# A change to a kernel

A Trainium2 kernel in Tile. Each change is traced through the code before it is run; then its result is given, and at the end why.

## The inputs

From the reference program:

~~~python
D_MODEL = 1024
BATCH = 1
SEQ = 512
DEPTH = 1
GRID_W = 64
HEAD_DIM = 64
N_Q_HEADS = 8
N_KV_HEADS = 2
GQA_GROUP = N_Q_HEADS // N_KV_HEADS
ATTN_W = N_Q_HEADS * HEAD_DIM
KV_W = N_KV_HEADS * HEAD_DIM
Q_BLOCK = 128
ROPE_THETA = 10000.0
SSD_HEAD_DIM = 64
SSD_HEADS = 8
SSD_W = SSD_HEADS * SSD_HEAD_DIM
SSD_GROUPS = 2
HEADS_PER_GROUP = SSD_HEADS // SSD_GROUPS
D_STATE = 64
D_CONV = 7
CONV_CH = SSD_W + 2 * SSD_GROUPS * D_STATE
CHUNK = 128
SPLIT_SIZES = (ATTN_W, KV_W, KV_W, SSD_W, CONV_CH, 2 * SSD_HEADS, 2 * D_MODEL)
IN_PROJ = sum(SPLIT_SIZES)
N_EXPERT_GROUPS = 4
EXPERTS_PER_GROUP = 4
N_EXPERTS = N_EXPERT_GROUPS * EXPERTS_PER_GROUP
TOP_K_IN_GROUP = 2
D_EXPERT = 512
EPS = 1e-6
kernel_name = "hybrid_gqa_ssd_hiermoe_block"
_drawn_inputs = setup_inputs
def setup_inputs(seed: int = 0) -> dict:
    key = jax.random.key(seed)
    ks = jax.random.split(key, 24)
    f32 = jnp.float32
    L = DEPTH
    def nrm(k, shape, fan_in):
        return jax.random.normal(k, shape, f32) * (fan_in ** -0.5)
    def gain(k, shape):
        return 1.0 + 0.02 * jax.random.normal(k, shape, f32)
    dt0 = jnp.exp(jax.random.uniform(ks[9], (L, 2, SSD_HEADS), f32, math.log(1e-3), math.log(1e-1)))
    dt_bias = dt0 + jnp.log(-jnp.expm1(-dt0))
    return {
        "x": jax.random.normal(ks[0], (BATCH, SEQ, D_MODEL), f32),
        "norm_mix_w": gain(ks[1], (L, D_MODEL)),
        "w_in": nrm(ks[2], (L, D_MODEL, IN_PROJ), D_MODEL),
        "b_gate": 0.02 * jax.random.normal(ks[3], (L, 2 * D_MODEL), f32),
        "q_norm_w": gain(ks[4], (L, HEAD_DIM)),
        "k_norm_w": gain(ks[5], (L, HEAD_DIM)),
        "w_attn_o": nrm(ks[6], (L, ATTN_W, D_MODEL), ATTN_W),
        "conv_w": nrm(ks[7], (L, D_CONV, CONV_CH), D_CONV),
        "conv_b": 0.02 * jax.random.normal(ks[8], (L, CONV_CH), f32),
        "dt_bias": dt_bias,
        "a_log": jnp.log(jax.random.uniform(ks[10], (L, 2, SSD_HEADS), f32, 1.0, 16.0)),
        "d_skip": 1.0 + 0.1 * jax.random.normal(ks[11], (L, SSD_HEADS), f32),
        "ssd_norm_w": gain(ks[12], (L, SSD_W)),
        "w_ssd_o": nrm(ks[13], (L, SSD_W, D_MODEL), SSD_W),
        "w_out": nrm(ks[14], (L, D_MODEL, D_MODEL), D_MODEL),
        "norm_ffn_w": gain(ks[15], (L, D_MODEL)),
        "w_router_group": nrm(ks[16], (L, D_MODEL, N_EXPERT_GROUPS), D_MODEL),
        "b_router_group": 0.01 * jax.random.normal(ks[17], (L, N_EXPERT_GROUPS), f32),
        "w_router_expert": nrm(ks[18], (L, D_MODEL, N_EXPERTS), D_MODEL),
        "b_router_expert": 0.01 * jax.random.normal(ks[19], (L, N_EXPERTS), f32),
        "w1": nrm(ks[20], (L, N_EXPERTS, D_MODEL, D_EXPERT), D_MODEL),
        "w3": nrm(ks[21], (L, N_EXPERTS, D_MODEL, D_EXPERT), D_MODEL),
        "w2": nrm(ks[22], (L, N_EXPERTS, D_EXPERT, D_MODEL), D_EXPERT),
    }
def setup_inputs(seed=0):
    import zlib
    import numpy as np
    out = dict(_drawn_inputs(seed))
    spreads = {}
    factors = {'b_gate': 4.849,
     'q_norm_w': 8.0,
     'k_norm_w': 8.0,
     'norm_ffn_w': 2.86,
     'b_router_group': 4.088,
     'b_router_expert': 8.0}
    for name, (base, spread) in spreads.items():
        noise = np.random.default_rng([zlib.crc32(name.encode()), seed]).standard_normal(out[name].shape)
        drawn = base * np.exp(spread * noise) if base else spread * noise
        out[name] = __import__('jax').numpy.asarray(drawn.astype(out[name].dtype))
    for name, factor in factors.items():
        out[name] = (out[name] * factor).astype(out[name].dtype)
    return out
~~~

## The kernel

This version passes the check below. Parts that the changes do not touch are left out, as marked.

~~~python
import math
from contextlib import ExitStack
import numpy as np
import concourse.bass as bass
import concourse.tile as tile
from concourse import mybir
from concourse._compat import with_exitstack
F32 = mybir.dt.float32
F32R = mybir.dt.float32r
BF16 = mybir.dt.bfloat16
I32 = mybir.dt.int32
AF = mybir.ActivationFunctionType
# ... lines 13 to 15 left out
P = 128
S = 512
D = 1024
NT = S // P
KD = D // P
NH = 8
HD = 64
NE = 16
DE = 512
EPS = 1e-6
C_ID, C_TF, C_TB, C_TS, C_IO = 0, 128, 256, 384, 512
C_TOK = 640
C_TC = 644
# ... lines 29 to 36 stand in the diff
R_CW, R_CB, R_BG, R_SN, R_N = 32, 74, 80, 96, 100
def constants():
    c = np.zeros((P, C_N), np.float32)
    p = np.arange(P)
    c[:, C_ID:C_ID + P] = np.eye(P)
    c[:, C_TF:C_TF + P] = p[:, None] <= p[None, :]
    c[:, C_TB:C_TB + P] = p[:, None] >= p[None, :]
    c[:, C_TS:C_TS + P] = p[:, None] < p[None, :]
# ... lines 45 to 49 left out
    tok = np.arange(S)
# ... lines 51 to 56 left out
    c[:, C_COS:C_COS + 256] = cos.reshape(NT, P, HD).transpose(1, 0, 2).reshape(P, 256)
    c[:, C_SIN:C_SIN + 256] = sin.reshape(NT, P, HD).transpose(1, 0, 2).reshape(P, 256)
    return c
@with_exitstack
def tile_block(ctx: ExitStack, tc: tile.TileContext, x, norm_mix_w, w_in, b_gate, q_norm_w, k_norm_w,
               w_attn_o, conv_w, conv_b, dt_bias, a_log, d_skip, ssd_norm_w, w_ssd_o, w_out,
               norm_ffn_w, w_router_group, b_router_group, w_router_expert, b_router_expert,
               w1, w3, w2, consts, out):
    nc = tc.nc
    V, A, T, G = nc.vector, nc.scalar, nc.tensor, nc.gpsimd
    x, out = x[0], out[0]
    ctx.enter_context(tc.manual_schedule(engines={nc.sync.engine}))
    cp = ctx.enter_context(tc.tile_pool(name="cp", bufs=1))
# ... lines 70 to 94 stand in the diff
            V.tensor_tensor(a, y, y, op=ALU.mult)
            V.scalar_tensor_tensor(a, a, -0.5, v, op0=ALU.mult, op1=ALU.mult)
            V.scalar_tensor_tensor(y, a, 1.5, y, op0=ALU.add, op1=ALU.mult)
# ... lines 98 to 106 stand in the diff
    def piece(k, n, nm, parts):
        raw = rawp.tile([P, 1024], F32, tag="raw", name=nm + "_r")[:, :k * n].rearrange("p (k n) -> p k n", k=k)
        for (a, b, s) in parts:
            nc.sync.dma_start(raw[:, :, a:b], s)
        return wsplit(raw, k, n, nm)
    def mm3(ps, lh, ll, rh, rl, first, last):
# ... lines 113 to 127 stand in the diff
    iota = cst[:, C_IO:C_IO + P]
    identr = cp.tile([P, P], F32R, name="identr")
    V.tensor_copy(identr, ident)
    ones = cp.tile([P, P], F32, name="ones")
    G.memset(ones, 1.0)
    rows = cp.tile([P, P], F32, name="rows")
    G.memset(rows, 0.0)
    dsk = cp.tile([4, 2], F32, name="dsk")
# ... lines 136 to 140 left out
    V.tensor_copy(rows[0:4, :].rearrange("p (h q) -> p h q", h=2), dsk.unsqueeze(2).to_broadcast([4, 2, 64]))
    pc = cp.tile([P, R_N], F32, name="pc")
    prm = cp.tile([P, 180], F32, name="prm")
    for a, b, s in ((0, 16, dt_bias), (16, 32, a_log), (32, 96, q_norm_w), (96, 160, k_norm_w),
                    (160, 164, b_router_group), (164, 180, b_router_expert)):
        s = s[0] if len(s.shape) == 2 else s[0].rearrange("a b -> (a b)")
        G.dma_start(prm[:, a:b], s.partition_broadcast(P))
# ... lines 148 to 155 stand in the diff
        v = tiny.tile([P, 1], F32, tag="vv", name=nm + "_v")
        V.tensor_scalar(v, ss, 1.0 / D, EPS, op0=ALU.mult, op1=ALU.add)
        r = tiny.tile([P, 1], F32, tag="rr", name=nm + "_rs")
        rsqrt(r, v, 1, nm)
        V.scalar_tensor_tensor(h, xt, r, wrow, op0=ALU.mult, op1=ALU.mult)
    pst = bank("tp", "pst")
# ... lines 162 to 168 stand in the diff
            for j in range(4):
                T.transpose(pt[:, j * P:(j + 1) * P], h[:, (kb * 4 + j) * P:(kb * 4 + j + 1) * P], ident)
            split(hTh[kb][:, :, t * P:(t + 1) * P], hTl[kb][:, :, t * P:(t + 1) * P],
                  pt.rearrange("p (k s) -> p k s", k=4))
    w_in_v = w_in[0].rearrange("(k p) f -> p k f", p=P)
    def proj_chan(c0, nm, evac):
        banks = [bank("mm", "%s_b%d" % (nm, j)) for j in range(2)]
        for kh in range(2):
            wh, wl = piece(4, 256, "%s_w%d" % (nm, kh), [(0, 256, w_in_v[:, kh * 4:kh * 4 + 4, c0:c0 + 256])])
            for j in range(2):
                for k in range(4):
                    mm3(banks[j], wh[:, k, j * P:(j + 1) * P], wl[:, k, j * P:(j + 1) * P],
                        hTh[kh][:, k, :], hTl[kh][:, k, :], kh + k == 0, kh + k == 4)
        for j in range(2):
            evac(j, banks[j])
    def proj_tok(cols, n, kn, nm, evac, banks_):
        for k0, k1 in zip(kn[:-1], kn[1:]):
            wh, wl = piece(k1 - k0, n, "%s_w%d" % (nm, k0),
                           [(a, b, w_in_v[:, k0:k1, c0:c0 + b - a]) for a, b, c0 in cols])
            for t in range(NT):
                for kk in range(k0, k1):
                    ts_ = slice(t * P, (t + 1) * P)
                    mm3(banks_[t], hTh[kk // 4][:, kk % 4, ts_], hTl[kk // 4][:, kk % 4, ts_],
# ... lines 192 to 205 stand in the diff
            A.activation(xc(m), u_[:, 0:S], AF.Identity,
                         scale=pc[:, R_CW + m:R_CW + m + 1], bias=pc[:, R_CB + m:R_CB + m + 1])
            for q in range(1, 7):
                i = R_CW + q * 6 + m
# ... lines 210 to 224 stand in the diff
    dt, da, An, wend, etot = [t64(n).rearrange("p (c d h) -> p c d h", c=NT, d=2)
                              for n in ("dt", "da", "An", "wend", "etot")]
# ... lines 227 to 233 stand in the diff
    V.reciprocal(r, r)
    V.tensor_tensor(s_, u, r, op=ALU.mult)
    V.tensor_tensor(z_, s_, s_, op=ALU.mult)
    V.tensor_scalar(pl, z_, 1.0 / 17, None, op0=ALU.mult)
    for n in (15, 13, 11, 9, 7, 5, 3):
        V.scalar_tensor_tensor(pl, pl, 1.0 / n, z_, op0=ALU.add, op1=ALU.mult)
    V.scalar_tensor_tensor(pl, pl, 1.0, s_, op0=ALU.add, op1=ALU.mult)
    V.tensor_scalar(u, dr2, 0.0, None, op0=ALU.max)
    V.scalar_tensor_tensor(fl(dt), pl, 2.0, u, op0=ALU.mult, op1=ALU.add)
    aexp = t64("aexp", 16)
    A.activation(aexp, prm[:, 16:32], AF.Exp)
    V.scalar_tensor_tensor(da.rearrange("p c d h -> p c (d h)"), dt.rearrange("p c d h -> p c (d h)"), -1.0,
                           aexp.unsqueeze(1).to_broadcast([P, NT, 16]), op0=ALU.mult, op1=ALU.mult)
    pa = bank("sc", "pa")
# ... lines 248 to 251 left out
        V.tensor_copy(An[:, :, d, :], pa[:, d * 32:(d + 1) * 32].rearrange("p (c h) -> p c h", h=8))
    A.activation(fl(etot), pa[:, 64:128], AF.Exp)
    V.tensor_tensor(fl(wend), pa[:, 64:128], fl(An), op=ALU.subtract)
    A.activation(wend, wend, AF.Exp)
    V.tensor_tensor(wend, wend, dt, op=ALU.mult)
    pat = bank("sc", "pat")
    T.transpose(pat[:64, :P], fl(An), ident)
# ... lines 259 to 267 stand in the diff
    pt = bank("tp", "pbt")
# ... lines 269 to 282 stand in the diff
        for g in range(2):
            st = bank("sc", "st%d_%d" % (c, g))
            for d in range(2):
                T.matmul(st[d * 64:(d + 1) * 64, :256], lhsT=B_tok[:, c, g * 64:(g + 1) * 64],
                         rhs=xw[:, d, g * 4:g * 4 + 4, :].rearrange("p h q -> p (h q)"), start=True, stop=True)
            A.activation(St[:, c, g * 256:(g + 1) * 256], st[:, :256], AF.Copy)
    V.memset(Sa[0:64, 0, :], 0.0)
    V.memset(Sa[64:128, 3, :], 0.0)
    for lo_, cur, nxt in ((0, 0, 1), (64, 3, 2), (0, 1, 2), (64, 2, 1), (0, 2, 3), (64, 1, 0)):
        sl = slice(lo_, lo_ + 64)
        d = lo_ // 64
        if (d == 0 and cur == 0) or (d == 1 and cur == 3):
            V.tensor_copy(Sa[sl, nxt, :], St[sl, cur, :])
        else:
            V.tensor_tensor(Sa[sl, nxt, :].rearrange("p (h q) -> p h q", q=64),
# ... lines 298 to 313 stand in the diff
            gs_ = slice(g * 64, (g + 1) * 64)
            cs = slice(c * P, (c + 1) * P)
            pcb = bank("sc", "pcb" + un)
            T.matmul(pcb[:, :P], lhsT=BC[gs_, 0, cs], rhs=BC[gs_, 1, cs], start=True, stop=True)
# ... lines 318 to 324 stand in the diff
                                 bias=An[:, c, d, g * 4 + hh:g * 4 + hh + 1])
            A.activation(seg, seg, AF.Exp, scale=-1.0)
            for d in range(2):
                for hh in range(4):
# ... lines 329 to 337 stand in the diff
            for hh in range(4):
                h = g * 4 + hh
                o = py[(h % 2) * 64:(h % 2) * 64 + 64, (h // 2) * P:(h // 2 + 1) * P]
                T.matmul(o, lhsT=x_tok[:, c, h * 64:(h + 1) * 64], rhs=M[:, hh, :], start=True, stop=False)
                T.matmul(o, lhsT=Sa[:, c, h * 64:(h + 1) * 64], rhs=E2[:, hh, :], start=False, stop=True)
# ... lines 343 to 373 stand in the diff
        wv = w_.rearrange("p (a b c) -> p a b c", a=2, b=2)
        wo = wsw[:, j, :].rearrange("p (a b c) -> p a b c", a=2, b=2)
# ... lines 376 to 394 stand in the diff
            src = qv[:, a:a + n, :].rearrange("p h (e b c) -> p h e b c", e=2, b=2)
            dst = t1.rearrange("p (h e b c) -> p h e b c", e=2, b=2, c=16)[:, a:a + n]
            wsv = ws[:, j, t, :].rearrange("p (e b c) -> p e b c", e=2, b=2)
            for b in range(2):
                for e in range(2):
                    V.tensor_tensor(dst[:, :, e, b, :], src[:, :, e, 1 - b, :],
                                    wsv[:, e, b, :].unsqueeze(1).to_broadcast([P, n, 16]), op=ALU.mult)
            V.tensor_tensor(qv[:, a:a + n, :], qv[:, a:a + n, :],
                            wc[:, j, t, :].unsqueeze(1).to_broadcast([P, n, HD]), op=ALU.mult)
        V.tensor_tensor(qkr[t], qkr[t], t1, op=ALU.add)
    ksh = b4("ksh", F32R, "p (g s) -> p g s", g=2)
    ksl = b4("ksl", F32R, "p (g s) -> p g s", g=2)
    def pair_split(dst, src):
        A.activation(dst[:, :, 0, :], src, AF.Copy)
        V.tensor_tensor(dst[:, :, 1, :], src, dst[:, :, 0, :].bitcast(F32), op=ALU.subtract)
    def head_t(tiles, j, nm):
        pt = psp.tile([P, 512], F32R, tag="tp", name=nm)
# ... lines 412 to 415 left out
    for t in range(NT):
        k_ = b2("kd%d" % t, F32R, "p (g j a d) -> p g j a d", g=2, j=2, a=2)
        src = qkr[t][:, 512:640].rearrange("p (g d) -> p g d", g=2)
        for a_ in range(2):
            A.activation(k_[:, :, 0, a_, :], src, AF.Copy)
        for a_ in range(2):
            V.tensor_tensor(k_[:, :, 1, a_, :], src, k_[:, :, 0, 0, :].bitcast(F32), op=ALU.subtract)
        kd.append(k_.rearrange("p g j a d -> p (g j) a d"))
# ... lines 424 to 431 stand in the diff
        if h % 4 == 0:
            qd = []
            for t in range(NT):
                q_ = b2("qd%d_%d" % (h, t), F32R, "p (h a d) -> p h a d", h=4, a=2)
                pair_split(q_, qkr[t][:, h * HD:(h + 4) * HD].rearrange("p (h d) -> p h d", d=HD))
# ... lines 437 to 443 stand in the diff
            for q2 in range(2):
                qt = 2 * qh + q2
                un = "%d_%d" % (h, qt)
                sc = bank("sc", "sc" + un)
                ql = qs[:, qt * P:(qt + 1) * P]
                T.matmul(sc, lhsT=ql, rhs=ksh[:, kv, :], start=True, stop=False)
                T.matmul(sc, lhsT=ql, rhs=ksl[:, kv, :], start=False, stop=True)
                nm = tiny.tile([P, 1], F32, tag="nm", name="nm" + un)
                V.tensor_reduce(nm, sc, axis=AX.X, op=ALU.max, negate=True)
                pr_ = b2("pr" + un)
                sm = tiny.tile([P, 1], F32, tag="sm", name="sm" + un)
                A.activation(pr_, sc, AF.Exp, bias=nm, accum_out=sm)
                V.reciprocal(sm, sm)
                if NORM_ACT:
                    A.activation(pr_, pr_, AF.Copy, scale=sm)
                else:
                    V.tensor_scalar(pr_, pr_, sm, None, op0=ALU.mult)
                pt = bank("tp", "ppt" + un)
# ... lines 462 to 465 left out
            for kt in range(NT):
                o = po[:, qh * 256:(qh + 1) * 256]
                T.matmul(o, lhsT=v_s[:, kt, kv, :], rhs=PTh[:, kt, :], start=(kt == 0), stop=False)
                T.matmul(o, lhsT=v_s[:, kt, kv, :], rhs=PTl[:, kt, :], start=False, stop=(kt == NT - 1))
        hb = (h % 2) * 64
        if h % 2 == 0:
            ar = b2("ar%d" % h)
        tm = b2("tm%d" % h)[0:64, :]
        A.activation(tm, po[64:128, :], AF.Copy)
# ... lines 475 to 481 stand in the diff
            A.activation(gat[m // 4][:, m % 4, :], bk, AF.Identity, bias=pc[:, R_BG + m:R_BG + m + 1])
# ... lines 483 to 490 stand in the diff
        wah, wal = piece(4, 256, "wa%d" % b, [(0, 256, wa_v[:, :, b * 256:(b + 1) * 256])])
        wsh, wsl = piece(4, 256, "wo%d" % b, [(0, 256, wo_v[:, :, b * 256:(b + 1) * 256])])
        for j in range(2):
            m = 2 * b + j
            js = slice(j * P, (j + 1) * P)
            pA = bank("mm", "pA%d" % m)
            for k in range(4):
                mm3(pA, wah[:, k, js], wal[:, k, js], attT_h[:, k, :], attT_l[:, k, :], k == 0, k == 3)
            pS = bank("mm", "pS%d" % m)
            for k in range(4):
                mm3(pS, wsh[:, k, js], wsl[:, k, js], ssdT_h[:, k, :], ssdT_l[:, k, :], k == 0, k == 3)
            ga, gs = gat[m // 4][:, m % 4, :], gat[2 + m // 4][:, m % 4, :]
            V.tensor_tensor(ga, ga, pA, op=ALU.mult)
# ... lines 504 to 509 stand in the diff
    mk = cp.tile([P, NT, NE], F32, name="mk")
    mkb = cp.tile([P, NT, NE], BF16, name="mkb")
    cw = cp.tile([P, NT, NE], F32, name="cw")
    rev = cp.tile([P, 4], F32, name="rev")
    V.tensor_scalar(rev, iota[:, 0:4], -1.0, 4.0, op0=ALU.mult, op1=ALU.add)
    onb = cp.tile([P, P], BF16, name="onb")
    tsb = cp.tile([P, P], BF16, name="tsb")
    V.memset(onb, 1.0)
    V.tensor_copy(tsb, cst[:, C_TS:C_TS + P])
    def first_max(val, tg, nm):
        mx = tiny.tile([P, 1], F32, tag=tg + "mx", name=nm + "mx")
        V.reduce_max(mx, val, axis=AX.X)
        o = tiny.tile([P, 4], F32, tag=tg + "oh", name=nm + "oh")
        V.scalar_tensor_tensor(o, val, mx, rev, op0=ALU.is_equal, op1=ALU.mult)
        bst = tiny.tile([P, 1], F32, tag=tg + "bst", name=nm + "bst")
        V.reduce_max(bst, o, axis=AX.X)
        V.tensor_scalar(o, o, bst, None, op0=ALU.is_equal)
        return mx, o
    def softmax4(val, tg, nm):
        nmx = tiny.tile([P, 1], F32, tag=tg + "nmx", name=nm + "nmx")
        V.tensor_reduce(nmx, val, axis=AX.X, op=ALU.max, negate=True)
        e = tiny.tile([P, 4], F32, tag=tg + "e", name=nm + "e")
        sm = tiny.tile([P, 1], F32, tag=tg + "sm", name=nm + "sm")
        A.activation(e, val, AF.Exp, bias=nmx, accum_out=sm)
        V.reciprocal(sm, sm)
# ... lines 535 to 542 stand in the diff
                T.transpose(pt[:, j * P:(j + 1) * P], h2[:, (kb * 4 + j) * P:(kb * 4 + j + 1) * P], ident)
            split(hh_[:, kb * 4:kb * 4 + 4, :], hl_[:, kb * 4:kb * 4 + 4, :], pt.rearrange("p (k s) -> p k s", k=4))
        pl_ = bank("sc", "plg%d" % t)
        for k in range(KD):
            mm3(pl_[:20, :P], wr_h[:, k, :], wr_l[:, k, :], hh_[:, k, :], hl_[:, k, :], k == 0, k == KD - 1)
        lgT = tiny.tile([20, P], F32, tag="lgT", name="lgT%d" % t)
        V.tensor_copy(lgT, pl_[:20, :P])
        plt_ = bank("sc", "plt%d" % t)
        T.transpose(plt_[:, :20], lgT, ident[:20, :20])
        lg = tiny.tile([P, 20], F32, tag="lg", name="lg%d" % t)
# ... lines 553 to 555 left out
        fp = tiny.tile([P, 4, 4], F32, tag="fp", name="fp%d" % t)
        V.tensor_tensor(fp, lg[:, 4:20].rearrange("p (g k) -> p g k", g=4),
                        go.unsqueeze(2).to_broadcast([P, 4, 4]), op=ALU.mult)
        fs = tiny.tile([P, 4], F32, tag="fs", name="fs%d" % t)
# ... lines 560 to 562 left out
        p2 = tiny.tile([P, 4], F32, tag="p2", name="p2%d" % t)
        V.scalar_tensor_tensor(p2, o1, -2.0, pf, op0=ALU.mult, op1=ALU.add)
        _, o2 = first_max(p2, "b", "b%d" % t)
        V.tensor_tensor(o1, o1, o2, op=ALU.add)
        gb = go.unsqueeze(2).to_broadcast([P, 4, 4])
        V.tensor_tensor(mk[:, t, :].rearrange("p (g k) -> p g k", g=4), gb,
                        o1.unsqueeze(1).to_broadcast([P, 4, 4]), op=ALU.mult)
        V.tensor_copy(mkb[:, t, :], mk[:, t, :])
        wi = tiny.tile([P, 4], F32, tag="wi", name="wi%d" % t)
        wsum = tiny.tile([P, 1], F32, tag="wsum", name="wsum%d" % t)
        V.tensor_tensor(wi, pf, o1, op=ALU.mult)
        V.reduce_sum(wsum, wi, axis=AX.X)
        V.reciprocal(wsum, wsum)
# ... lines 576 to 585 stand in the diff
        return piece(2, 512, "wt%d_%d" % (nh, kq), [(0, 512, wv[:, kq * 2:kq * 2 + 2, nh * 512:(nh + 1) * 512])])
    def wout_mm(bk, t, kq, w):
        for k in range(2):
            kk = kq * 2 + k
            ts_ = slice(t * P, (t + 1) * P)
            mm3(bk, mTh[kk // 4][:, kk % 4, ts_], mTl[kk // 4][:, kk % 4, ts_], w[0][:, k, :], w[1][:, k, :],
                kk == 0, kk == KD - 1)
    def x2_add(t, nh, bk):
        xs = x2h[t // 2][:, t % 2, nh * 512:(nh + 1) * 512]
        V.tensor_tensor(xs, xs, bk, op=ALU.add)
    pos = [bank("mm", "px0_%d" % t) for t in range(NT)]
# ... lines 597 to 599 left out
            wout_mm(pos[t], t, kq, w)
    for t in range(NT):
        x2_add(t, 0, pos[t])
    wl4 = [wout_piece(1, kq) for kq in range(4)]
    for t in range(NT):
        bk = bank("mm", "px1_%d" % t)
        for kq in range(4):
# ... lines 607 to 613 stand in the diff
        route(t, h2)
    pp = bank("sc", "pp")
    for t in range(NT):
        o = pp[:, t * NE:(t + 1) * NE]
        for t2 in range(t):
            T.matmul(o, lhsT=onb, rhs=mkb[:, t2, :], start=(t2 == 0), stop=False)
        T.matmul(o, lhsT=tsb, rhs=mkb[:, t, :], start=(t == 0), stop=True)
    for t in range(NT):
        T.matmul(pp[:, 64:64 + NE], lhsT=onb, rhs=mkb[:, t, :], start=(t == 0), stop=(t == NT - 1))
    cnt = cp.tile([P, NE], F32, name="cnt")
    V.tensor_copy(cnt, pp[:, 64:64 + NE])
    slot = cp.tile([P, NT, NE], F32, name="slot")
    df = cp.tile([P, NT, NE], F32, name="df")
    for t in range(NT):
        V.scalar_tensor_tensor(slot[:, t, :], cnt, cst[:, C_TOK + t:C_TOK + t + 1], pp[:, t * NE:(t + 1) * NE],
                               op0=ALU.add, op1=ALU.subtract)
    V.tensor_tensor(df, pp[:, 0:64].rearrange("p (t e) -> p t e", t=NT), slot, op=ALU.subtract)
    V.tensor_tensor(df, df, mk, op=ALU.mult)
    V.tensor_tensor(slot, slot, df, op=ALU.add)
    rc = cp.tile([P, NT, NE, 5], BF16, name="rc")
    V.tensor_copy(rc[:, :, :, 0:2],
                  cst[:, C_TC:C_TC + 8].rearrange("p (t j) -> p t j", j=2).unsqueeze(2).to_broadcast([P, NT, NE, 2]))
    V.tensor_copy(rc[:, :, :, 2], cw)
    V.tensor_tensor(df, cw, rc[:, :, :, 2], op=ALU.subtract)
# ... lines 638 to 653 stand in the diff
        ix, c = slots(sl_cols, rhs_cols, nm)
        g = b4("g" + nm)
# ... lines 656 to 662 stand in the diff
        ix, c, g = st
        hh_ = b4("hh" + nm, F32R, "p (k s) -> p k s", k=KD)
        hl_ = b4("hl" + nm, F32R, "p (k s) -> p k s", k=KD)
        for kb in range(2):
            pt = bank("tp", "pg%s_%d" % (nm, kb))
            for j in range(4):
                T.transpose(pt[:, j * P:(j + 1) * P], g[:, (kb * 4 + j) * P:(kb * 4 + j + 1) * P], ident)
            split(hh_[:, kb * 4:kb * 4 + 4, :], hl_[:, kb * 4:kb * 4 + 4, :], pt.rearrange("p (k s) -> p k s", k=4))
        pb = []
        for w, wn in ((w1s, "u"), (w3s, "v")):
            p_ = bank("mm", "p%s%s" % (wn, nm))
            for q in range(2):
                raw = raw8(w[:, q * 4:q * 4 + 4, :], 4, 512, "%s%s_%d" % (wn, nm, q))
                for q2 in range(2):
                    wh, wl = wsplit(raw[:, q2 * 2:q2 * 2 + 2, :], 2, 512, "%s%s_%d%d" % (wn, nm, q, q2))
                    for k in range(2):
                        kk = q * 4 + q2 * 2 + k
                        mm3(p_, hh_[:, kk, :], hl_[:, kk, :], wh[:, k, :], wl[:, k, :], kk == 0, kk == KD - 1)
            pb.append(p_)
        sl = b2("sl" + nm)
        A.activation(sl, pb[0], AF.Silu)
        V.tensor_tensor(sl, sl, pb[1], op=ALU.mult)
        return ix, c, sl
    def stage2(st, w2s, nm, small):
        ix, c, sl = st
        gh = b2("gh" + nm, F32R, "p (k s) -> p k s", k=4)
        gl = b2("gl" + nm, F32R, "p (k s) -> p k s", k=4)
        pt = bank("tp", "pq" + nm)
# ... lines 691 to 693 left out
        py = [bank("sc", "y%d%s" % (n, nm)) for n in range(2)]
        for k in range(4):
            if small:
                wh, wl = piece(1, D, "w%s_%d" % (nm, k), [(0, D, w2s[:, k:k + 1, :])])
            else:
                if k % 2 == 0:
                    raw = raw8(w2s[:, k:k + 2, :], 2, D, "w%s_%d" % (nm, k))
                wh, wl = wsplit(raw[:, k % 2:k % 2 + 1, :], 1, D, "w%s_%d" % (nm, k))
            for n in range(2):
                ns = slice(n * 512, (n + 1) * 512)
                mm3(py[n], gh[:, k, :], gl[:, k, :], wh[:, 0, ns], wl[:, 0, ns], k == 0, k == 3)
        y = b4("ys" + nm)
        for n in range(2):
            A.activation(y[:, n * 512:(n + 1) * 512], py[n], AF.Copy, scale=c)
        G.indirect_dma_start(out, bass.IndirectOffsetOnAxis(ap=ix[:, 0:1], axis=0), y, None, compute_op=ALU.add)
# ... lines 709 to 722 left out
    nxi = cp.tile([P, NE + 1], I32, name="nxi")
    nxf = cp.tile([P, NE + 1], F32, name="nxf")
# ... lines 725 to 729 left out
    tab = cp.tile([P, NE, 2 * NT], F32, name="tab")
# ... lines 731 to 733 left out
    cur = cp.tile([P, 2 * NT], F32, name="cur")
    rcx = cp.tile([P, NT, 5], BF16, name="rcx")
    dfx = cp.tile([P, NT], F32, name="dfx")
    tot = nc.values_load(nxi[0:1, NE:NE + 1], min_val=0, max_val=48)
    with tc.If(tot > 0):
        with tc.For_i(0, NE) as e:
            nx_e = nc.values_load(nxi[0:1, bass.ds(e, 1)], min_val=0, max_val=3)
            with tc.If(nx_e > 0):
# ... lines 742 to 744 left out
                V.tensor_tensor(dfx, cur[:, NT:], rcx[:, :, 2], op=ALU.subtract)
                V.tensor_copy(rcx[:, :, 3], dfx)
                V.tensor_tensor(dfx, dfx, rcx[:, :, 3], op=ALU.subtract)
                V.tensor_copy(rcx[:, :, 4], dfx)
                with tc.For_i(0, nx_e):
                    V.tensor_scalar(cur[:, 0:NT], cur[:, 0:NT], -128.0, None, op0=ALU.add)
                    st = stage0(lambda t: cur[:, t:t + 1], lambda t: rcx[:, t, :], "x")
# ... lines 752 to 757 stand in the diff
def kernel(**inputs):
    import concourse.bacc as bacc
    from concourse.bass_utils import run_bass_kernel_spmd
    nc = bacc.Bacc("TRN2", target_bir_lowering=False, num_devices=1)
    arrays, args = {}, []
    vals = {n: np.ascontiguousarray(inputs[n]) for n in _INS}
    vals["consts"] = constants()
    for name, a in vals.items():
        arrays["in_%s_dram" % name] = a
        args.append(nc.dram_tensor("in_%s_dram" % name, a.shape, mybir.dt.from_np(a.dtype), kind="ExternalInput").ap())
    args.append(nc.dram_tensor("out_0_dram", (1, S, D), F32, kind="ExternalOutput").ap())
# ... lines 769 to 772 left out
~~~

## The check

Each version is built for the chip and then run in the instruction-level simulator with its race detector on. The run must end, and the outputs must be finite and agree with the reference within bounds. A version can fail by a data race, a semaphore race, a deadlock, NaN or inf, wrong values, a read of memory that it has not written, or a refusal by the build. The simulator fills memory that was never written with NaN and refuses most reads of bytes that still belong to an earlier tile. Tile gives a tile its slot at its first write; tiles of one tag take their slots in the order in which the code first writes them, while other ready work may be reordered; a deadlock over slots is found when the kernel is built.

## Change 1, to the kernel above

~~~diff
--- before.py
+++ after.py
@@ -29,8 +29,9 @@
 C_COS = 652
 C_SIN = C_COS + 256
 C_N = C_SIN + 256
-NB_RAW, NB_WHL = 4, 2
-NB8, NB4, NB2, NBUP = 12, 6, 8, 2
+NB_RAW, NB_WHL = 3, 2
+NA8, NA4, NA2 = 5, 6, 9
+NE8, NB4, NB2 = 8, 9, 6
 HP = 100000
 NORM_ACT = True
 GORD = (0, 1, 2, 3, 4, 5, 6, 7)
@@ -70,25 +71,27 @@
     tiny = ctx.enter_context(tc.tile_pool(name="tiny", bufs=2))
     rawp = ctx.enter_context(tc.tile_pool(name="rawp", bufs=NB_RAW))
     whl = ctx.enter_context(tc.tile_pool(name="whl", bufs=NB_WHL))
-    sb = ctx.enter_context(tc.tile_pool(name="sb", bufs=1))
     psp = ctx.enter_context(tc.tile_pool(name="psp", bufs=2, space=PSUM))
     h2_d = tc.dram_tile([S, D], F32, name="h2_d")
     at_d = tc.dram_tile([64, P], F32, name="at_d")
     tab_d = tc.dram_tile([NE, P, 2 * NT], F32, name="tab_d")
     def bank(tag, nm):
-        return psp.tile([P, 512], F32, tag=tag, name=nm, bufs=4 if tag == "mm" else 2)
-    def slot_tile(tag, cols, bufs, dt, nm, pat=None, **kw):
-        t_ = sb.tile([P, cols], dt, tag=tag, name=nm, bufs=bufs)
-        return t_.rearrange(pat, **kw) if pat else t_
-    def b8(nm, dt=F32, pat="p (k s) -> p k s", **kw):
-        return slot_tile("b8", 2048, NB8, dt, nm, pat, **(kw or dict(k=4)))
-    def b4(nm, dt=F32, pat=None, **kw):
-        return slot_tile("b4", 1024, NB4, dt, nm, pat, **kw)
-    def b2(nm, dt=F32, pat=None, **kw):
-        return slot_tile("b2", 512, NB2, dt, nm, pat, **kw)
-    def rsqrt(y, v, n, nm):
-        t = tiny.tile([P, n], I32, tag="rq_t%d" % n, name=nm + "_t") if n < 512 else b2(nm + "_t", I32)
-        a = tiny.tile([P, n], F32, tag="rq_a%d" % n, name=nm + "_a") if n < 512 else b2(nm + "_a")
+        return psp.tile([P, 512], F32, tag=tag, name=nm, bufs={"mm": 3, "ac": 1}.get(tag, 2))
+    def pool(name, side=None):
+        st = ExitStack()
+        p = st.enter_context(tc.tile_pool(name=name, bufs=1, side=side, reuse_waits="tile"))
+        return p, st
+    def alloc(pl_, tag, kb, bufs):
+        def f(nm, dt=F32, pat=None, **kw):
+            t_ = pl_.tile([P, kb * 256], dt, tag=tag, name=nm, bufs=bufs)
+            return t_.rearrange(pat, **kw) if pat else t_
+        return f
+    def rsqrt(y, v, n, nm, tmp=None):
+        if tmp is None:
+            t = tiny.tile([P, n], I32, tag="rq_t%d" % n, name=nm + "_t")
+            a = tiny.tile([P, n], F32, tag="rq_a%d" % n, name=nm + "_a")
+        else:
+            t, a = tmp
         V.tensor_scalar(t, v.bitcast(I32), 1, None, op0=ALU.logical_shift_right)
         V.tensor_scalar(y.bitcast(I32), t, -1, 0x5F3759DF, op0=ALU.mult, op1=ALU.add)
         for _ in range(3):
@@ -98,9 +101,12 @@
     def split(hi, lo, src):
         A.activation(hi, src, AF.Copy)
         V.tensor_tensor(lo, src, hi.bitcast(F32), op=ALU.subtract)
+    wpools, wcount = [whl], [0]
     def wsplit(raw, k, n, nm):
-        hi = whl.tile([P, 1024], F32R, tag="hi", name=nm + "_h")[:, :k * n].rearrange("p (k n) -> p k n", k=k)
-        lo = whl.tile([P, 1024], F32R, tag="lo", name=nm + "_l")[:, :k * n].rearrange("p (k n) -> p k n", k=k)
+        wp = wpools[wcount[0] % len(wpools)]
+        wcount[0] += 1
+        hi = wp.tile([P, 1024], F32R, tag="hi", name=nm + "_h")[:, :k * n].rearrange("p (k n) -> p k n", k=k)
+        lo = wp.tile([P, 1024], F32R, tag="lo", name=nm + "_l")[:, :k * n].rearrange("p (k n) -> p k n", k=k)
         with tc.high_priority(HP):
             split(hi, lo, raw)
         return hi, lo
@@ -113,15 +119,21 @@
         T.matmul(ps, lhsT=lh, rhs=rh, start=first, stop=False)
         T.matmul(ps, lhsT=lh, rhs=rl, start=False, stop=False)
         T.matmul(ps, lhsT=ll, rhs=rh, start=False, stop=last)
+    gp, gp_x = pool("gp")
+    g8 = alloc(gp, "g8", 8, 4)
+    qp, qp_x = pool("qp")
+    hp, hp_x = pool("hp", "right")
+    h8 = alloc(hp, "h8", 8, 4)
+    ap0, ap0_x = pool("ap0")
     xts = []
     for t in range(NT):
-        xt = b4("xt%d" % t)
+        xt = ap0.tile([P, D], F32, tag="xt", name="xt%d" % t, bufs=4)
         nc.sync.dma_start(xt, x[t * P:(t + 1) * P, :])
         xts.append(xt)
-    nmw = b4("nmw")
+    nmw = ap0.tile([P, D], F32, tag="nmw", name="nmw")
     nc.scalar.dma_start(nmw, norm_mix_w[0].partition_broadcast(P))
-    cst = cp.tile([P, C_N], F32, name="cst")
-    nc.scalar.dma_start(cst, consts)
+    cst = cp.tile([P, C_COS], F32, name="cst")
+    nc.scalar.dma_start(cst, consts[:, 0:C_COS])
     ident = cst[:, C_ID:C_ID + P]
     trif = cst[:, C_TF:C_TF + P]
     trib = cst[:, C_TB:C_TB + P]
@@ -148,8 +160,9 @@
     wr = cp.tile([P, KD, 20], F32, name="wr")
     G.dma_start(wr[:, :, 0:4], w_router_group[0].rearrange("(k p) f -> p k f", p=P))
     G.dma_start(wr[:, :, 4:20], w_router_expert[0].rearrange("(k p) f -> p k f", p=P))
-    hTh = [b8("hTh%d" % i, F32R) for i in range(2)]
-    hTl = [b8("hTl%d" % i, F32R) for i in range(2)]
+    K4 = "p (k s) -> p k s"
+    hTh = [h8("hTh%d" % i, F32R, K4, k=4) for i in range(2)]
+    hTl = [h8("hTl%d" % i, F32R, K4, k=4) for i in range(2)]
     def norm_tile(xt, wrow, h, nm):
         ss = tiny.tile([P, 1], F32, tag="ss", name=nm + "_ss")
         A.activation(h, xt, AF.Square, accum_out=ss)
@@ -162,7 +175,7 @@
     T.transpose(pst[:, :P], rows, ident)
     V.tensor_copy(pc, pst[:, :R_N])
     for t in range(NT):
-        h = b4("h%d" % t)
+        h = ap0.tile([P, D], F32, tag="h", name="h%d" % t, bufs=2)
         norm_tile(xts[t], nmw, h, "n%d" % t)
         for kb in range(2):
             pt = bank("tp", "ptx%d_%d" % (t, kb))
@@ -192,14 +205,22 @@
                         wh[:, kk - k0, :], wl[:, kk - k0, :], kk == 0, kk == KD - 1)
         for t in range(NT):
             evac(t, banks_[t])
-    xT = b8("xT")
-    BC = b4("BC", pat="p (k s) -> p k s", k=2)
+    ap0_x.close()
+    ap1, ap1_x = pool("ap1")
+    a8 = alloc(ap1, "a8", 8, NA8)
+    a4 = alloc(ap1, "a4", 4, NA4)
+    def a2(nm, dt=F32, pat=None, **kw):
+        t_ = ap1.tile([P, 520], dt, tag="a2", name=nm, bufs=NA2)[:, 0:512]
+        return t_.rearrange(pat, **kw) if pat else t_
+    b2, b4 = a2, a4
+    xT = a8("xT", F32, K4, k=4)
+    BC = a4("BC", F32, "p (k s) -> p k s", k=2)
     def xc(m):
         return xT[:, m, :] if m < 4 else BC[:, m - 4, :]
     for b in (2, 0, 1):
         def ev(j, bk, b=b):
             m = 2 * b + j
-            u_ = sb.tile([P, S + 6], F32, tag="up", name="up%d" % m, bufs=NBUP)
+            u_ = ap1.tile([P, 520], F32, tag="a2", name="up%d" % m, bufs=NA2)
             V.memset(u_[:, 0:3], 0.0)
             V.memset(u_[:, S + 3:S + 6], 0.0)
             A.activation(u_[:, 3:S + 3], bk, AF.Copy)
@@ -210,15 +231,15 @@
                 V.scalar_tensor_tensor(xc(m), u_[:, q:q + S], pc[:, i:i + 1], xc(m), op0=ALU.mult, op1=ALU.add)
             A.activation(xc(m), xc(m), AF.Silu)
         proj_chan(1280 + 256 * b, "xbc%d" % b, ev)
-    qkr = [sb.tile([P, 640], F32, tag="qk", name="qk%d" % t, bufs=4) for t in range(NT)]
-    v_s = b4("v_s", F32R, "p (t g d) -> p t g d", t=NT, g=2)
+    qkr = [qp.tile([P, 640], F32, tag="qk", name="qk%d" % t, bufs=4) for t in range(NT)]
+    v_s = qp.tile([P, NT, 2, P], F32R, tag="v_s", name="v_s")
     dtr = cp.tile([P, NT, 16], F32, name="dtr")
     def ev_kv(t, bk):
         A.activation(qkr[t][:, 512:640], bk[:, 0:128], AF.Copy)
         vv = bk[:, 128:256].rearrange("p (g d) -> p g d", g=2)
         split(v_s[:, t, :, 0:64], v_s[:, t, :, 64:128], vv)
         V.tensor_tensor(dtr[:, t, :], bk[:, 256:272], prm[:, 0:16], op=ALU.add)
-    kvb = [bank("mm", "kv_b%d" % t)[:, :272] for t in range(NT)]
+    kvb = [bank("mm" if t < 3 else "ac", "kv_b%d" % t)[:, :272] for t in range(NT)]
     proj_tok([(0, 256, 512), (256, 272, 2048)], 272, (0, 3, 6, 8), "kv", ev_kv, kvb)
     def t64(nm, f=NT * 16):
         return cp.tile([P, f], F32, name=nm)
@@ -227,7 +248,8 @@
     def fl(ap):
         return ap.rearrange("p c d h -> p (c d h)")
     dr2 = dtr.rearrange("p c d -> p (c d)")
-    u, r, s_, z_, pl = t64("sf_u"), t64("sf_r"), t64("sf_s"), t64("sf_z"), t64("sf_p")
+    sf = a2("sf")
+    u, r, s_, z_, pl = [sf[:, i * 64:(i + 1) * 64] for i in range(5)]
     V.scalar_tensor_tensor(u, dr2, -1.0, dr2, op0=ALU.mult, op1=ALU.min)
     A.activation(u, u, AF.Exp)
     V.tensor_scalar(r, u, 2.0, None, op0=ALU.add)
@@ -259,9 +281,9 @@
     at_s = cp.tile([64, P], F32, name="at_s")
     V.tensor_copy(at_s, pat[:64, :P])
     G.dma_start(at_d, at_s)
-    x_tok = b8("x_tok", pat="p (c f) -> p c f", c=NT)
-    B_tok = b2("B_tok", pat="p (c n) -> p c n", c=NT)
-    Cd = b4("Cd", pat="p (g s) -> p g s", g=2)
+    x_tok = a8("x_tok", F32, K4, k=4)
+    B_tok = a2("B_tok", F32, "p (c n) -> p c n", c=NT)
+    Cd = a4("Cd", F32, "p (g s) -> p g s", g=2)
     for g in range(2):
         for hf in range(2):
             A.activation(Cd[hf * 64:(hf + 1) * 64, g, :], BC[g * 64:(g + 1) * 64, 1, :], AF.Copy)
@@ -269,14 +291,14 @@
     for c in range(NT):
         T.transpose(pt[:, c * P:(c + 1) * P], BC[:, 0, c * P:(c + 1) * P], ident)
     A.activation(B_tok.rearrange("p c n -> p (c n)"), pt, AF.Copy)
-    St = b8("St")
-    Sa = b8("Sa")
+    St = a8("St", F32, K4, k=4)
+    Sa = a8("Sa", F32, K4, k=4)
     for c in range(NT):
         pt = bank("tp", "pxt%d" % c)
         for m in range(4):
             T.transpose(pt[:, m * P:(m + 1) * P], xT[:, m, c * P:(c + 1) * P], ident)
         A.activation(x_tok[:, c, :], pt, AF.Copy)
-        xw = b4("xw%d" % c, pat="p (d h q) -> p d h q", d=2, h=8)
+        xw = a4("xw%d" % c, F32, "p (d h q) -> p d h q", d=2, h=8)
         for d in range(2):
             V.tensor_tensor(xw[:, d], x_tok[:, c, :].rearrange("p (h q) -> p h q", q=64),
                             wend[:, c, d, :].unsqueeze(2).to_broadcast([P, 8, 64]), op=ALU.mult)
@@ -298,16 +320,12 @@
                             Sa[sl, cur, :].rearrange("p (h q) -> p h q", q=64),
                             etot[sl, cur, d, :].unsqueeze(2).to_broadcast([64, 8, 64]), op=ALU.mult)
             V.tensor_tensor(Sa[sl, nxt, :], Sa[sl, nxt, :], St[sl, cur, :], op=ALU.add)
-    def ev_q(t, bk):
-        A.activation(qkr[t][:, 0:512], bk, AF.Copy)
-    qb = [bank("mm", "q_b%d" % t) for t in range(NT)]
-    proj_tok([(0, 512, 0)], 512, (0, 2, 4, 6, 8), "q", ev_q, qb)
     yT = St
     for c in range(NT):
-        Ab = b8("Ab%d" % c, pat="p (d h i) -> p d h i", d=2, h=8)
+        Ab = a8("Ab%d" % c, F32, "p (d h i) -> p d h i", d=2, h=8)
         G.dma_start(Ab.rearrange("p d h i -> p (d h i)"),
                     at_d[c * 16:(c + 1) * 16, :].rearrange("r i -> (r i)").partition_broadcast(P))
-        py = bank("mm", "py%d" % c)
+        py = bank("ac", "py%d" % c)
         for g in range(2):
             hs = slice(g * 4, g * 4 + 4)
             un = "%d_%d" % (c, g)
@@ -318,7 +336,7 @@
             cbm = tiny.tile([P, 2, P], F32, tag="cbm", name="cbm" + un)
             V.tensor_tensor(cbm[:, 0, :], pcb[:, :P], trif, op=ALU.mult)
             V.tensor_tensor(cbm[:, 1, :], pcb[:, :P], trib, op=ALU.mult)
-            seg = b4("seg" + un, pat="p (d h i) -> p d h i", d=2, h=4)
+            seg = a4("seg" + un, F32, "p (d h i) -> p d h i", d=2, h=4)
             for d in range(2):
                 for hh in range(4):
                     A.activation(seg[:, d, hh, :], Ab[:, d, g * 4 + hh, :], AF.Relu, scale=-1.0,
@@ -329,9 +347,9 @@
                     V.scalar_tensor_tensor(seg[:, d, hh, :], seg[:, d, hh, :],
                                            dt[:, c, d, g * 4 + hh:g * 4 + hh + 1], cbm[:, d, :],
                                            op0=ALU.mult, op1=ALU.mult)
-            M = b2("M" + un, pat="p (h i) -> p h i", h=4)
+            M = a2("M" + un, F32, "p (h i) -> p h i", h=4)
             V.tensor_tensor(M, seg[:, 0], seg[:, 1], op=ALU.add)
-            E2 = b2("E2" + un, pat="p (h i) -> p h i", h=4)
+            E2 = a2("E2" + un, F32, "p (h i) -> p h i", h=4)
             A.activation(E2[0:64], Ab[0:64, 0, hs, :], AF.Exp)
             A.activation(E2[64:128], Ab[64:128, 1, hs, :], AF.Exp)
             V.tensor_tensor(E2, E2, Cd[:, g, cs].unsqueeze(1).to_broadcast([P, 4, P]), op=ALU.mult)
@@ -343,31 +361,38 @@
         for m in range(4):
             V.scalar_tensor_tensor(yT[:, m, cs], xT[:, m, cs], pc[:, m:m + 1], py[:, m * P:(m + 1) * P],
                                    op0=ALU.mult, op1=ALU.add)
+    def ev_q(t, bk):
+        A.activation(qkr[t][:, 0:512], bk, AF.Copy)
+    qb = [bank("mm" if t < 3 else "ac", "q_b%d" % t) for t in range(NT)]
+    proj_tok([(0, 512, 0)], 512, (0, 2, 4, 6, 8), "q", ev_q, qb)
+    zs = g8("zs", F32, K4, k=4)
     for b in range(2):
         def ev_z(j, bk, b=b):
-            zt = b2("z%d" % (2 * b + j))
-            A.activation(zt, bk, AF.Silu)
-            V.tensor_tensor(yT[:, 2 * b + j, :], yT[:, 2 * b + j, :], zt, op=ALU.mult)
+            A.activation(zs[:, 2 * b + j, :], bk, AF.Copy)
         proj_chan(768 + 256 * b, "z%d" % b, ev_z)
-    pr = bank("mm", "pr")
+    A.activation(zs, zs, AF.Silu)
+    V.tensor_tensor(yT, yT, zs, op=ALU.mult)
+    pr = bank("ac", "pr")
     for m in range(4):
-        sq = b2("ysq%d" % m)
+        sq = a2("ysq%d" % m)
         A.activation(sq, yT[:, m, :], AF.Square)
         T.matmul(pr, lhsT=ones, rhs=sq, start=(m == 0), stop=(m == 3))
-    vv = b2("nv")
+    vv = a2("nv")
     V.tensor_scalar(vv, pr, 1.0 / 512, EPS, op0=ALU.mult, op1=ALU.add)
-    rr = b2("nr")
-    rsqrt(rr, vv, S, "rsy")
-    ssdT_h = b8("ssdT_h", F32R)
-    ssdT_l = b8("ssdT_l", F32R)
+    rr = a2("nr")
+    rsqrt(rr, vv, S, "rsy", (a2("rsy_t", I32), a2("rsy_a")))
+    ssdT_h = a8("ssdT_h", F32R, K4, k=4)
+    ssdT_l = a8("ssdT_l", F32R, K4, k=4)
     for m in range(4):
         V.tensor_tensor(yT[:, m, :], yT[:, m, :], rr, op=ALU.mult)
         sw = pc[:, R_SN + m:R_SN + m + 1]
         A.activation(ssdT_h[:, m, :], yT[:, m, :], AF.Copy, scale=sw)
         V.scalar_tensor_tensor(ssdT_l[:, m, :], yT[:, m, :], sw, ssdT_h[:, m, :].bitcast(F32),
                                op0=ALU.mult, op1=ALU.subtract)
-    wc = b2("wc", pat="p (j t d) -> p j t d", j=2, t=NT)
-    ws = b2("ws", pat="p (j t d) -> p j t d", j=2, t=NT)
+    cs_t = b4("cs_t")[:, 0:512]
+    nc.scalar.dma_start(cs_t, consts[:, C_COS:C_COS + 512])
+    wc = b2("wc", F32, "p (j t d) -> p j t d", j=2, t=NT)
+    ws = b2("ws", F32, "p (j t d) -> p j t d", j=2, t=NT)
     wsw = cp.tile([P, 2, HD], F32, name="wsw")
     for j in range(2):
         w_ = prm[:, 32 + 64 * j:96 + 64 * j]
@@ -376,19 +401,19 @@
         for b in range(2):
             V.tensor_copy(wo[:, :, b, :], wv[:, :, 1 - b, :])
         sc = 1.0 / math.sqrt(HD) if j == 0 else 1.0
-        for src, base, dst in ((w_, C_COS, wc), (wsw[:, j, :], C_SIN, ws)):
-            V.scalar_tensor_tensor(dst[:, j], cst[:, base:base + 256].rearrange("p (t d) -> p t d", t=NT), sc,
+        for src, base, dst in ((w_, 0, wc), (wsw[:, j, :], 256, ws)):
+            V.scalar_tensor_tensor(dst[:, j], cs_t[:, base:base + 256].rearrange("p (t d) -> p t d", t=NT), sc,
                                    src.unsqueeze(1).to_broadcast([P, NT, HD]), op0=ALU.mult, op1=ALU.mult)
     ssq = cp.tile([P, NT, 10], F32, name="ssq")
     rsq = cp.tile([P, NT, 10], F32, name="rsq")
     for t in range(NT):
-        t1 = sb.tile([P, 640], F32, tag="t1", name="sq%d" % t, bufs=1)
+        t1 = b4("sq%d" % t)[:, 0:640]
         A.activation(t1, qkr[t], AF.Square)
         V.reduce_sum(ssq[:, t, :], t1.rearrange("p (h d) -> p h d", d=HD), axis=AX.X)
     V.tensor_scalar(ssq, ssq, 1.0 / HD, EPS, op0=ALU.mult, op1=ALU.add)
     rsqrt(rsq.rearrange("p t h -> p (t h)"), ssq.rearrange("p t h -> p (t h)"), 40, "rsqk")
     for t in range(NT):
-        t1 = sb.tile([P, 640], F32, tag="t1", name="rt%d" % t, bufs=1)
+        t1 = b4("rt%d" % t)[:, 0:640]
         qv = qkr[t].rearrange("p (h d) -> p h d", d=HD)
         V.tensor_tensor(qv, qv, rsq[:, t, :].unsqueeze(2).to_broadcast([P, 10, HD]), op=ALU.mult)
         for j, (a, n) in enumerate(((0, 8), (8, 2))):
@@ -424,8 +449,8 @@
     for g in range(2):
         A.activation(ksh[:, g, :], head_t(kd, 2 * g, "pkh%d" % g), AF.Copy)
         A.activation(ksl[:, g, :], head_t(kd, 2 * g + 1, "pkl%d" % g), AF.Copy)
-    attT_h = b8("attT_h", F32R)
-    attT_l = b8("attT_l", F32R)
+    attT_h = a8("attT_h", F32R, K4, k=4)
+    attT_l = a8("attT_l", F32R, K4, k=4)
     ar = None
     for h in range(NH):
         kv = h // 4
@@ -437,7 +462,7 @@
                 qd.append(q_)
         qs = b2("qs%d" % h, F32R)
         A.activation(qs, head_t(qd, h % 4, "pqt%d" % h), AF.Copy)
-        po = bank("mm", "po%d" % h)
+        po = bank("ac", "po%d" % h)
         for qh in range(2):
             PTh = b4("PTh%d_%d" % (h, qh), F32R, "p (k q) -> p k q", k=NT)
             PTl = b4("PTl%d_%d" % (h, qh), F32R, "p (k q) -> p k q", k=NT)
@@ -475,7 +500,7 @@
         V.tensor_tensor(ar[hb:hb + 64, :], po[0:64, :], tm, op=ALU.add)
         if h % 2 == 1:
             split(attT_h[:, h // 2, :], attT_l[:, h // 2, :], ar)
-    gat = [b8("gat%d" % i) for i in range(4)]
+    gat = [g8("gat%d" % i, F32, K4, k=4) for i in range(4)]
     for b in GORD:
         def ev_g(j, bk, b=b):
             m = 2 * b + j
@@ -483,8 +508,11 @@
         proj_chan(2064 + 256 * b, "g%d" % b, ev_g)
     for i in range(4):
         A.activation(gat[i], gat[i], AF.Sigmoid)
-    mTh = [b8("mTh%d" % i, F32R) for i in range(2)]
-    mTl = [b8("mTl%d" % i, F32R) for i in range(2)]
+    hp_x.close()
+    mp, mp_x = pool("mp", "right")
+    m8 = alloc(mp, "m8", 8, 4)
+    mTh = [m8("mTh%d" % i, F32R, K4, k=4) for i in range(2)]
+    mTl = [m8("mTl%d" % i, F32R, K4, k=4) for i in range(2)]
     wa_v = w_attn_o[0].rearrange("(k p) f -> p k f", p=P)
     wo_v = w_ssd_o[0].rearrange("(k p) f -> p k f", p=P)
     for b in range(4):
@@ -504,6 +532,15 @@
             V.tensor_tensor(gs, gs, pS, op=ALU.mult)
             V.tensor_tensor(ga, ga, gs, op=ALU.add)
             split(mTh[m // 4][:, m % 4, :], mTl[m // 4][:, m % 4, :], ga)
+    ap1_x.close()
+    qp_x.close()
+    gp_x.close()
+    ep = ctx.enter_context(tc.tile_pool(name="ep", bufs=1, reuse_waits="tile"))
+    e8 = alloc(ep, "e8", 8, NE8)
+    whl2 = ctx.enter_context(tc.tile_pool(name="whl2", bufs=2, reuse_waits="tile"))
+    wpools.append(whl2)
+    lp, lp_x = pool("lp", "right")
+    l4 = alloc(lp, "l4", 4, 4)
     wr_h = cp.tile([P, KD, 20], F32R, name="wr_h")
     wr_l = cp.tile([P, KD, 20], F32R, name="wr_l")
     split(wr_h, wr_l, wr)
@@ -535,8 +572,8 @@
         V.tensor_scalar(e, e, sm, None, op0=ALU.mult)
         return e
     def route(t, h2):
-        hh_ = b4("h2h%d" % t, F32R, "p (k s) -> p k s", k=KD)
-        hl_ = b4("h2l%d" % t, F32R, "p (k s) -> p k s", k=KD)
+        hh_ = l4("h2h%d" % t, F32R, "p (k s) -> p k s", k=KD)
+        hl_ = l4("h2l%d" % t, F32R, "p (k s) -> p k s", k=KD)
         for kb in range(2):
             pt = bank("tp", "ph2_%d_%d" % (t, kb))
             for j in range(4):
@@ -576,10 +613,10 @@
         V.tensor_scalar(wi, wi, wsum, gv, op0=ALU.mult, op1=ALU.mult)
         V.tensor_tensor(cw[:, t, :].rearrange("p (g k) -> p g k", g=4), gb,
                         wi.unsqueeze(1).to_broadcast([P, 4, 4]), op=ALU.mult)
-    x2h = [b8("x2_%d" % i, pat="p (t d) -> p t d", t=2) for i in range(2)]
+    x2h = [lp.tile([P, 2, D], F32, tag="x2", name="x2_%d" % i, bufs=2) for i in range(2)]
     for i in range(2):
         nc.sync.dma_start(x2h[i], x[i * 256:(i + 1) * 256, :].rearrange("(t p) d -> p t d", p=P))
-    nfw = b4("nfw")
+    nfw = l4("nfw")
     nc.scalar.dma_start(nfw, norm_ffn_w[0].partition_broadcast(P))
     wv = w_out[0].rearrange("(k p) f -> p k f", p=P)
     def wout_piece(nh, kq):
@@ -607,7 +644,7 @@
             wout_mm(bk, t, kq, wl4[kq])
         x2_add(t, 1, bk)
         xr = x2h[t // 2][:, t % 2, :]
-        h2 = b4("h2_%d" % t)
+        h2 = l4("h2_%d" % t)
         norm_tile(xr, nfw, h2, "f%d" % t)
         G.dma_start(out[t * P:(t + 1) * P, :], xr)
         G.dma_start(h2_d[t * P:(t + 1) * P, :], h2)
@@ -638,16 +675,21 @@
     V.tensor_copy(rc[:, :, :, 3], df)
     V.tensor_tensor(df, df, rc[:, :, :, 3], op=ALU.subtract)
     V.tensor_copy(rc[:, :, :, 4], df)
+    lp_x.close()
+    mp_x.close()
+    xp, xp_x = pool("xp", "right")
+    b4 = alloc(xp, "b4", 4, NB4)
+    b2 = alloc(xp, "b2", 2, NB2)
     def slots(sl_cols, rhs_cols, nm):
         pi = bank("tp", "pi" + nm)
         for t in range(NT):
-            oh = sb.tile([P, P], BF16, tag="oh", name="oh%s_%d" % (nm, t), bufs=4)
+            oh = xp.tile([P, P], BF16, tag="oh", name="oh%s_%d" % (nm, t), bufs=4)
             V.tensor_scalar(oh, iota, sl_cols(t), None, op0=ALU.is_equal)
             T.matmul(pi[:, 0:5], lhsT=oh, rhs=rhs_cols(t), start=(t == 0), stop=(t == NT - 1))
-        ti = tiny.tile([P, 2], F32, tag="ti", name="ti" + nm, bufs=3)
+        ti = tiny.tile([P, 2], F32, tag="ti", name="ti" + nm, bufs=6)
         V.reduce_sum(ti[:, 0:1], pi[:, 0:2], axis=AX.X)
         V.reduce_sum(ti[:, 1:2], pi[:, 2:5], axis=AX.X)
-        ix = tiny.tile([P, 1], I32, tag="ix", name="ix" + nm, bufs=3)
+        ix = tiny.tile([P, 1], I32, tag="ix", name="ix" + nm, bufs=6)
         V.tensor_copy(ix, ti[:, 0:1])
         return ix, ti[:, 1:2]
     def stage0(sl_cols, rhs_cols, nm):
@@ -656,7 +698,7 @@
         G.indirect_dma_start(g, None, h2_d, bass.IndirectOffsetOnAxis(ap=ix[:, 0:1], axis=0))
         return ix, c, g
     def raw8(src, k, n, nm):
-        raw = b8(nm + "_r", pat="p (k n) -> p k n", k=k)
+        raw = e8(nm + "_r", F32, "p (k n) -> p k n", k=k)
         nc.sync.dma_start(raw, src)
         return raw
     def stage1(st, w1s, w3s, nm):
@@ -752,6 +794,7 @@
                     st = stage1(st, w1v[bass.ds(e, 1)].rearrange("o p k f -> p (o k) f"),
                                 w3v[bass.ds(e, 1)].rearrange("o p k f -> p (o k) f"), "x")
                     stage2(st, w2v[bass.ds(e, 1)].rearrange("o p k f -> p (o k) f"), "x", False)
+    xp_x.close()
 _INS = ["x", "norm_mix_w", "w_in", "b_gate", "q_norm_w", "k_norm_w", "w_attn_o", "conv_w", "conv_b",
         "dt_bias", "a_log", "d_skip", "ssd_norm_w", "w_ssd_o", "w_out", "norm_ffn_w",
         "w_router_group", "b_router_group", "w_router_expert", "b_router_expert", "w1", "w3", "w2"]
~~~

### Trace

1. The diff in order, without judgement.
   - Constants: `NB_RAW` goes 4→3. New counts are `NA8, NA4, NA2 = 5, 6, 9` and `NE8, NB4, NB2 = 8, 9, 6`.
   - `bank`: `mm` has 3 banks, new `ac` 1, others 2. Pool `sb` goes; `pool`/`alloc` come; `rsqrt` takes `tmp`.
   - `wsplit` rotates over `wpools`.
   - Pools `gp`, `qp`, `hp` (right) and `ap0` open; `cst` shrinks to `C_COS` columns; `ap0` gives way to `ap1` with tags a8, a4, a2.
   - `up` tiles move to a2, `qkr`/`v_s` to `qp`, the softplus scratch to `sf`.
   - Bank `kv_b3` becomes `ac`; the q projection moves behind the scan with `q_b3` in `ac`; `py`, `pr`, `po` use `ac`.
   - z goes through `zs` in `gp`; `cs_t` is loaded by DMA; the q/k scratch uses a4.
   - `hp`→`mp`; `ap1`, `qp`, `gp` close; `ep`, `whl2`, `lp` open; later `xp` replaces `lp` and `mp`.

2. PSUM: 3 + 1 + 2 + 2 = 8 banks of 2 KiB, exactly the 16 KiB per partition. Each tile is [P, 512] fp32, one bank. The count fits.

3. SBUF in bytes at the fullest point. `rawp` 3·4096 = 12288, `whl` 2·8192 = 16384, `gp` 4·8192 = 32768, `qp` 4·2560 + 4096 = 14336. `ap1` is 40960 + 24576 + 9·2080 = 84256, and `hp` 32768. The sum is 192800, plus `cp` and `tiny`.
   The old version: 16384 + 16384 + 98304 + 24576 + 16384 + 4160 + 2560 + 10240 + 1024 = 190016, plus the same small pools with 2048 more for `cst` and 1280 more for the five `sf_*` tiles, so 193344. The extra `ti`/`ix` slots add at most about 192 bytes at 32-byte padding. The new peak, about 192992 on the same base, stays under the old one.
   Expert phase: 28672 + 65536 + 16384 + 50176 = 160768. Router phase: 28672 + 65536 + 16384 + 65536 = 176128. Both are lower.

4. Are pools closed while tiles are still read? `hTh` and `hTl` are last read by the gate `proj_chan`, before `hp_x.close()`. `attT_*`, `ssdT_*` and `gat` end in the b loop before `ap1_x.close()` and `gp_x.close()`. `mTh`, `x2h` and `h2` end before `lp_x.close()` and `mp_x.close()`. On each side the closing order is last in, first out. The new pools reuse bytes with `reuse_waits="tile"`, which names waits on the old tiles.

5. a8 with five slots. First writes: `xT`, `x_tok`, `St`, `Sa`, `Ab0` fill all five. `Ab1` takes `Ab0`'s slot after c = 0, and so on to `Ab3`. After the scan `xT`, `x_tok`, `Sa` and `Ab3` are free while `yT = St` lives; `ssdT_h`, `ssdT_l`, `attT_h`, `attT_l` need four. The count is 5 of 5, with no cycle.

6. a4 with six: `BC` and `Cd` persist through the scan, leaving four for `xw` and `seg`. Attention holds `ksh`, `ksl`, `PTh`, `PTl`.
   a2 with nine: rope holds `wc`, `ws` and four `kd`. A head holds four `qd`, `qs`, `pr`, `ar`, `tm`, eight in all. The norm holds `nv`, `nr`, `rsy_t`, `rsy_a` and squares. All fit.

7. Are unwritten bytes read? `up` has 520 columns; memsets cover 0:3 and 515:518, the copy 3:515, and the last read is 6:518. `sf` uses 5·64 = 320 columns, each part written before its read. `zs` is read whole after m = 0..3 are written. `cs_t` takes consts columns 652..1163, and `C_N` = 1164; base 0 gives cos and 256 gives sin. The `t1` slice is written over all 640 columns. `C_TC + 8` = 652 still lies inside the short `cst`. These close by count.

8. Bank `ac` has one slot, in code order: `kv_b3`, `py0..3`, `q_b3`, `pr`, `po0..7`. Could the q pieces hold both `whl` slots while `q_b3` waits for `py3`? Yes, but the scan matmuls use no `whl` tile, so `py3` finishes and `q_b3` proceeds. Moving q behind the scan is what keeps that order. `qkr[t][:, 0:512]` is first read in the `sq` loop, still later.

9. `pos = [bank("mm", "px0_%d" % t) for t in range(NT)]` still asks for four `mm` tiles where three slots exist. Is that a deadlock? The loop head (lines 597 to 599) is left out; the shown body `wout_mm(pos[t], t, kq, w)` fits kq outside t. `px0_3` cannot start until `x2_add` of `px0_0`, which needs `px0_0`'s kq = 1, 2, 3. The kq = 0 piece stays held for `px0_3`.
   With two `whl` slots kq = 2 would never be written. But `wpools.append(whl2)` comes before, and consecutive pieces alternate: kq 0 and 2 in one pool, 1 and 3 in the other, 2 + 2 slots. All four are resident, `px0_0..2` complete out of code order, `px0_0` is released, and `px0_3` runs. This needs other ready matmuls to pass the blocked first write, which the check's slot rule permits.

10. `px1`: `wl4` keeps four pieces. In the old code two slots sufficed only because the four `px1` banks ran kq = 0 before kq = 2, so reordering on this engine was already necessary. Now four slots hold all of `wl4`, and each `px1_t` can finish with one bank. `wl4[0]` waits for `px0_3`, which does not depend on it.

11. Sync order is fixed: `wa`/`wo` raws, `x2h`, then the wout raws. `x2h` waits for tiles of older pools whose releases need only earlier raws. `raw` with three slots frees at each split. In the b loop `pS` of j = 1 waits for `pA` of j = 0, which V frees; no circle.

12. `lp` with four l4 slots: `nfw`, `h2_0`, `h2h0`, `h2l0`; `h2_1` waits until `h2_0`, `h2h0` or `h2l0` is released. `gp`: `zs`, `gat0..2`, then `gat3` after `zs` is multiplied. In the expert part `b4` and `b2` are rebound before the stages are called. A stage needs `g`, `hh`, `hl`, `ys` of nine and `sl`, `gh`, `gl` of six. `e8` has eight against at most six raws per expert: 2 for u, 2 for v and, where `small` is false, 2 for w2. The driver lines 709 to 722 are left out.

13. Operands: `ac` banks are read only by V and A, and DMAs touch SBUF and DRAM only. In-place `Silu` on `zs` and the three-dimensional multiply into `yT` are SBUF operands. The Trainium skill (PSUM page) says a `first_mm` clears a whole bank over the written quadrants; the groups inside `py` and `po` keep their order, and each tile still owns its bank.

14. Weighing: no certain fault is found. The riskiest access is the first write of `px0_3` with three `mm` slots, closed by `wpools.append(whl2)`, which makes four resident pieces. The forecast is a pass, with the remaining doubt on a slot deadlock at the build.

Verdict before the run: it passes the check (chance of passing: 77 in 100).

### Result

The version passed the check.

## Why change 1 passed

A near version deadlocked:

~~~text
DeadlockException: Deadlock detected!
Tile wt0_2_h_3324 (needed by I-3326, InstActivation from kernel.py::102) is waiting for a slot of tag 'hi' of pool 'whl' (bufs=2); all of that tag's slots are held by wt0_0_h_3264, wt0_1_h_3294.
Tile wt1_1_r_3392 (needed by I-3393, InstDMACopy from kernel.py::113) is waiting for a slot of tag 'raw' of pool 'rawp' (bufs=3); all of that tag's slots are held by wt0_2_r_3322, wt0_3_r_3352, wt1_0_r_3386.
Tile px0_3_3261 (needed by I-3286, InstMatmult from kernel.py::116) is waiting for a slot of tag 'mm' of pool 'psp' (bufs=3); all of that tag's slots are held by px0_0_3258, px0_1_3259, px0_2_3260.
[cut]
~~~

From that version to this one (the hunks that bear on the fault; one other is left out):

~~~diff
--- before.py
+++ after.py
@@ -102,7 +102,10 @@
         A.activation(hi, src, AF.Copy)
         V.tensor_tensor(lo, src, hi.bitcast(F32), op=ALU.subtract)
+    wpools, wcount = [whl], [0]
     def wsplit(raw, k, n, nm):
-        hi = whl.tile([P, 1024], F32R, tag="hi", name=nm + "_h")[:, :k * n].rearrange("p (k n) -> p k n", k=k)
-        lo = whl.tile([P, 1024], F32R, tag="lo", name=nm + "_l")[:, :k * n].rearrange("p (k n) -> p k n", k=k)
+        wp = wpools[wcount[0] % len(wpools)]
+        wcount[0] += 1
+        hi = wp.tile([P, 1024], F32R, tag="hi", name=nm + "_h")[:, :k * n].rearrange("p (k n) -> p k n", k=k)
+        lo = wp.tile([P, 1024], F32R, tag="lo", name=nm + "_l")[:, :k * n].rearrange("p (k n) -> p k n", k=k)
         with tc.high_priority(HP):
             split(hi, lo, raw)
@@ -533,6 +536,8 @@
     qp_x.close()
     gp_x.close()
-    ep, ep_x = pool("ep")
+    ep = ctx.enter_context(tc.tile_pool(name="ep", bufs=1, reuse_waits="tile"))
     e8 = alloc(ep, "e8", 8, NE8)
+    whl2 = ctx.enter_context(tc.tile_pool(name="whl2", bufs=2, reuse_waits="tile"))
+    wpools.append(whl2)
     lp, lp_x = pool("lp", "right")
     l4 = alloc(lp, "l4", 4, 4)
~~~

The near version breaks in the first w_out pass. `pos = [bank("mm", "px0_%d" % t) for t in range(NT)]` asks for four `mm` tiles, and this change cuts the tag to three slots. `px0_3` must wait for an earlier `px0` tile, whose group needs all four kq pieces. Meanwhile `px0_3` has still to read pieces 0 and 1, so their hi/lo slots stay held.

The near version's message shows that cycle. `px0_3` waits for `mm`, held by `px0_0`, `px0_1` and `px0_2`. `wt0_2_h` waits for `hi` in `whl` (bufs=2), held by `wt0_0_h` and `wt0_1_h`. The `raw` wait is the queue backing up behind them.

Of the lines that differ, the ones that decide are `wpools.append(whl2)`, with the pool `whl2` opened just above it, and `wp = wpools[wcount[0] % len(wpools)]`. With two pools of two slots, pieces alternate and all four are resident. `px0_0` then completes, `x2_add` releases its bank, and `px0_3` can start.

The rule comes from the stated slot behaviour and the message: a slot is taken at the first write, and other ready work may pass a blocked one. The `ac` bank and the reused pool space also held in the run. The Trainium skill's PSUM page gives 8 banks of 2 KiB, and 3 + 1 + 2 + 2 = 8 fills them. The simulator pass settles nothing about the chip.

The trace in hindsight. The forecast was right. Step 9 decided it: it found the fourth `mm` tile against three slots, the two-slot shortage in `whl` and the second pool that cures it, which is the cycle in the near message. The space sums recount to about 192992 against the old 193344 on the same base, and to 160768 and 176128 for the later phases. Step 9 rested on the left-out loop head and on reordering past a blocked write. Step 12 left the expert driver lines open. The pass settles, for this build, that no slot deadlock remains, including at `px0_3`. Step 8's remark that moving the q projection keeps the order is not isolated by any run (not run).

To carry over. When a change lowers a PSUM tag's slot count below the number of accumulators a loop opens together, count the operand pieces that the blocked accumulator still has to read, and check that the operand pools can hold them plus every piece the earlier accumulators need to finish.
